# A change to a kernel

A Trainium2 kernel in raw Bass. Each change is traced through the code before it is run; then its result is given, and at the end why.

## The inputs

From the reference program:

~~~python
D_MODEL = 1024
BATCH = 1
SEQ = 256
DEPTH = 2
N_EVEN = (DEPTH + 1) // 2
N_ODD = DEPTH // 2
DIFF_HEADS = 4
DIFF_QK_DIM = 64
DIFF_V_DIM = 2 * DIFF_QK_DIM
ATTN_Q_BLOCK = 128
MOBA_HEADS = 4
MOBA_HEAD_DIM = 128
MOBA_BLOCK = 256
MOBA_TOPK = 3
MOBA_Q_CHUNK = 64
DIFF_QK_W = DIFF_HEADS * 2 * DIFF_QK_DIM
DIFF_V_W = DIFF_HEADS * DIFF_V_DIM
MOBA_W = MOBA_HEADS * MOBA_HEAD_DIM
HY_IN_W = 2 * DIFF_QK_W + DIFF_V_W + 3 * MOBA_W
HY_MIX_W = DIFF_V_W + MOBA_W
GLA_HEADS = 4
GLA_K_W = D_MODEL // 2
GLA_V_W = D_MODEL
GLA_DK = GLA_K_W // GLA_HEADS
GLA_DV = GLA_V_W // GLA_HEADS
GLA_GATE_RANK = 16
GLA_GATE_NORM = 16.0
GLA_CHUNK = 64
GLA_IN_W = 2 * GLA_K_W + 2 * GLA_V_W + GLA_GATE_RANK
D_FF = 4 * D_MODEL
ROPE_THETA = 10000.0
LN_EPS = 1e-5
RMS_EPS = 1e-5
DEEPNORM_ALPHA = (2 * DEPTH) ** 0.25
DEEPNORM_BETA = (8 * DEPTH) ** -0.25
N_MIXERS = 2
N_ATTN_LAYERS = (DEPTH + 1) // 2
N_POOL_LAYERS = DEPTH // 2
GRID_W = 64
EPS = 1e-6
HEAD_DIM = 64
N_KV_HEADS = 4
def setup_inputs(seed=0):
    out = dict(first_inputs(seed))
    for name, value in second_inputs(seed + 1).items():
        if name != "x":
            out[name + "_2"] = value
    return out
def setup_inputs(seed=0):
    import zlib
    import numpy as np
    out = dict(_drawn_inputs(seed))
    spreads = {}
    factors = {'diff_subln': 8.0,
     'gla_b_gate': 8.0,
     'gla_norm': 8.0,
     'attn_norm_2': 3.687,
     'attn_q_gain_2': 8.0,
     'attn_k_gain_2': 7.687,
     'xattn_norm_2': 7.551,
     'mem_norm_2': 5.282,
     'ffn_conv_b_2': 2.941}
    for name, (base, spread) in spreads.items():
        noise = np.random.default_rng([zlib.crc32(name.encode()), seed]).standard_normal(out[name].shape)
        drawn = base * np.exp(spread * noise) if base else spread * noise
        out[name] = jnp.asarray(drawn.astype(out[name].dtype))
    for name, factor in factors.items():
        out[name] = (out[name] * factor).astype(out[name].dtype)
    return out
~~~

## The kernel

This version passes the check below. Parts that the changes do not touch are left out, as marked.

~~~python
from contextlib import ExitStack
import numpy as np
import concourse.bass as bass
from concourse import mybir
from concourse.alu_op_type import AluOpType as ALU
ACT = mybir.ActivationFunctionType
AX = mybir.AxisListType.X
F32 = mybir.dt.float32
F32R = mybir.dt.float32r
BF16 = mybir.dt.bfloat16
U8 = mybir.dt.uint8
P = 128
D = 1024
T = 256
TT = T // P
# ... lines 16 to 33 left out
FT2 = D_FF2 // P
# ... lines 35 to 44 left out
A_NAT = 0
# ... lines 46 to 60 left out
def plan():
    Stage.slabs = Stage.frees = Stage.readies = 0
    st = {}
    st["hy_in"] = Stage(12, 12, 6)
    st["hy_out"] = Stage(4, 0, 2)
# ... lines 66 to 80 left out
PREPS = ["hy_in", "hy_out", "ffn0", "gla", "gla_out", "ffn1", "mem0", "qkv", "wo", "xq0", "xo0", "conv0", "mem1", "xq1", "xo1", "conv1"]
# ... lines 82 to 93 left out
def build(nc, d):
    st, S = plan()
    out = d["out"]
    with ExitStack() as ctx:
# ... lines 98 to 109 left out
        xn = sb("xn", [P, TT, D])
        arena = sb("arena", [P, A_ALL])
        qk = sb("qk", [P, 16, T])
# ... lines 113 to 122 left out
        cw = sb("cw", [P, 2, 4, 2 * FT2])
# ... lines 124 to 136 left out
        ps = [ctx.enter_context(nc.psum_tensor(f"ps{i}", [P, CH], F32)) for i in range(8)]
# ... lines 138 to 143 left out
        rope_m = table(C_ROPE_M, 128), table(C_ROPE_M + 256, 128)
        rope_x = table(C_ROPE_X, 64), table(C_ROPE_X + 128, 64)
        def ar(col, *dims):
            n = int(np.prod(dims))
            v = arena[:, col:col + n]
            if len(dims) == 2:
                v = v.rearrange("p (a b) -> p a b", b=dims[1])
            elif len(dims) == 3:
                v = v.rearrange("p (a b c) -> p a b c", b=dims[1], c=dims[2])
            return v
        xflat = xn[:, :, :].rearrange("p t d -> p (t d)")
        mem = qk[:, 0:8, :].rearrange("p a b -> p (a b)").rearrange("p (t d) -> p t d", t=TT)
        qk_hi = qk[:, 8:16, :].rearrange("p a b -> p (a b)")
        wup = qk_hi[:, 0:512]
        bgate = qk_hi[0:1, 512:1024]
        hlow = qk_hi[:, 1024:1280]
        kd = xn[:, 0, :].rearrange("p (t n) -> p t n", t=TT)
        maskbf, identbf = bfc[:, 0:P], bfc[:, P:2 * P]
# ... lines 162 to 168 stand in the diff
            return ps[b][:, :].rearrange("p (a t) -> p a t", t=T)
        def bank4(b):
            return ps[b][:, :].rearrange("p (a t) -> p a t", t=P)
        def slab_a(buf, slot):
            return buf[:, slot, :].rearrange("p (k n) -> p k n", n=CH)
        def slab_b(buf, slot):
            return buf[:, slot, :].rearrange("p (k n) -> p k n", n=T)
        def slab_dn(buf, slot):
            return buf[:, slot, :].rearrange("p (k n) -> p k n", n=D)
        def two(v, s):
            return v.rearrange("p h (n a s) -> p (h n) a s", a=2, s=s)
        raw_loaded = [sem(f"raw_loaded{i}") for i in range(RAWS)]
        wh_ready = sem("wh_ready")
        wl_ready = sem("wl_ready")
        slab_used = sem("slab_used")
        bank_free = sem("bank_free")
        bank_ready = sem("bank_ready")
        tr_done = sem("tr_done")
# ... lines 187 to 191 left out
        cw_loaded = sem("cw_loaded")
        cw_T = sem("cw_T")
        cw_done = sem("cw_done")
# ... lines 195 to 206 left out
        rope_done = sem("rope_done")
        blk_T = sem("blk_T")
        blk_act = sem("blk_act")
        blk_dve = sem("blk_dve")
# ... lines 211 to 215 left out
        moba_free = sem("moba_free")
# ... lines 217 to 252 left out
        HY_PAIRS = []
        for t in range(TT):
            HY_PAIRS += [("diff", t, h) for h in range(4)] + [("moba", t, j) for j in range(2)]
        QK_PAIRS = [("gqa", t, j) for t in range(TT) for j in range(8)]
        XA_PAIRS = [("x", t, j) for t in range(TT) for j in range(2)]
        Q_HY, Q_QK = 0, len(HY_PAIRS)
        Q_XA = [Q_QK + len(QK_PAIRS), Q_QK + len(QK_PAIRS) + len(XA_PAIRS)]
        SCALE = {"diff": 64 ** -0.5, "moba": 128 ** -0.5, "gqa": 64 ** -0.5, "x": 256 ** -0.5}
        HY_FILLS = [(None, 0), (None, 2), ("diff", 0), ("diff", 2)] + [(None, b) for b in (8, 10, 12, 14)]
        QK_FILLS = [("gqa", 0), ("gqa", 4)] + [(None, b) for b in (0, 2, 4, 6)]
        def cols(kind, j):
            return {"diff": 2 * j, "moba": 8 + 2 * j, "gqa": 2 * j, "x": 2 * j}[kind]
        def key_pairs(kind, j):
            if kind == "gqa":
                return qk[:, 8 + 2 * (j // 2):10 + 2 * (j // 2), :]
            if j < 2:
                return qk[:, 4 + 2 * j:6 + 2 * j, :]
            return xn[:, 1, :].rearrange("p (b t) -> p b t", t=T)[:, 2 * (j - 2):2 * (j - 2) + 2, :]
# ... lines 271 to 289 left out
        def _(sp):
            def load(s, src, view, i=None, step=0):
                if s >= RAWS:
                    sp.wait_ge(wl_ready, at(i, step, s - RAWS + 1))
                sp.dma_start(view(raw, s % RAWS), src).then_inc(raw_loaded[s % RAWS], 16)
# ... lines 295 to 327 left out
            for c, n0 in enumerate((0, 512, 1536, 2048, 1024, 2560)):
                load_a(st["hy_in"].s0 + 2 * c, d["hy_w_in"], n0)
            for c in range(2):
                load_a(st["hy_out"].s0 + 2 * c, d["hy_w_out"], c * CH)
# ... lines 332 to 356 left out
            for t in range(TT):
                sp.wait_ge(xn_ready, xn_count("final", t))
                sp.dma_start(out[0, t * P:(t + 1) * P, :], xn[:, t, :]).then_inc(out_done, 16)
            sp.wait_ge(out_done, 16 * TT)
        @block.gpsimd
        def _(pool):
# ... lines 363 to 365 left out
            def small(dst, src):
                nc.gpsimd.dma_start(dst, src).then_inc(small_loaded, 16)
# ... lines 368 to 372 left out
            def norm(name, nh, scale, eps, ln=False, col=0):
                for t in range(TT):
                    pool.wait_ge(var_ready, norm_count(name, t))
                    dst = rstd[:, t, col:col + nh]
                    src = mv[:, t, 1:2] if ln else var[:, t, col:col + nh]
                    step(nc.gpsimd.tensor_scalar(dst, src, scale, eps, ALU.mult, ALU.add))
# ... lines 379 to 396 left out
            for l in range(2):
                for a in range(4):
                    src = d["ffn_conv_w"][l, a] if a < 3 else d["ffn_conv_b"][l]
                    nc.gpsimd.dma_start(cw_rows[:, l, a, :], src.rearrange("(j f) -> j f", f=P)).then_inc(cw_loaded, 16)
            pool.wait_ge(rope_done, 4)
# ... lines 402 to 464 left out
        def _(act):
# ... lines 466 to 486 left out
                nc.scalar.activation(dst(0), ps[base + 2 * (k[0] % 2)][:, :], ACT.Copy).then_inc(bank_free, 1)
                act.wait_ge(slab_used, at(i, 2 * nstep, s + 2))
                nc.scalar.activation(dst(1), ps[base + 2 * (k[0] % 2) + 1][:, :], ACT.Copy).then_inc(bank_free, 1)
            def copy_b(stage, j, dst, scale=1.0, base=0):
                act.wait_ge(slab_used, stage.s0 + j + 1)
                nc.scalar.activation(dst, bank2(base + j % 4), ACT.Copy, scale=scale).then_inc(bank_free, 1)
            def splits(stage, a, b):
                for j in range(a, b):
                    split(stage.s0 + j + LOOKAHEAD)
            def rms_stats(src, w, v, ts=range(TT)):
                for t in ts:
                    act.wait_ge(w, v(t))
                    nc.scalar.activation(xn[:, t, :], src[:, t, :], ACT.Square, accum_out=var[:, t, 0:1]).then_inc(var_ready, 1)
            def ln_squares(l):
                for t in range(TT):
                    act.wait_ge(mean_ready, TT * l + t + 1)
                    nc.scalar.activation(ar(SQ_JUNK, TT, D)[:, t, :], X[:, t, :], ACT.Square, bias=nmean[:, t:t + 1], accum_out=var[:, t, 0:1])\
# ... lines 504 to 511 stand in the diff
                        for a in range(2):
                            kp = key_pairs(kind, n + a * (2 if kind == "gqa" else 1))
                            for u in range(2):
                                hs = slice(64 * u, 64 * u + 64)
                                ins = nc.scalar.activation(kp[hs, u, :], bank2(bank + f % 4)[hs, a, :], ACT.Copy)
                    else:
                        ins = nc.scalar.activation(qk[:, n:n + 2, :], bank2(bank + f % 4), ACT.Copy)
                    ins.then_inc(blk_act, 1)
            def softmax(pairs, q0):
                def copy_pT(q):
                    kind, t, j = pairs[q - q0]
                    if kind != "diff":
                        return
                    w = width(kind, t)
                    act.wait_ge(pT_ready, q + 1)
                    if q >= 2:
                        act.wait_ge(pv_done, q - 1)
                    nc.scalar.activation(ar(HY_PT, 2, CH)[:, q % 2, 0:w], ps[ring(kind) + q % 2][:, 0:w], ACT.Copy).then_inc(wT_copied, 1)
                for q, (kind, t, j) in enumerate(pairs, q0):
                    w = width(kind, t)
                    pa, pt = pbuf(kind)
                    c = cols(kind, j)
                    act.wait_ge(nb_ready, q + 1)
                    if q >= 2:
                        act.wait_ge(pT_ready, q - 1)
                    for u in range(2):
                        ins = nc.scalar.activation(ar(pa, 2, 2, T)[:, q % 2, u, 0:w], bank2((q - q0) % ring(kind))[:, u, 0:w], ACT.Exp,
                                                   bias=nb[:, t, c + u:c + u + 1],
                                                   scale=qsc[:, t, 0, c + u:c + u + 1] if kind == "gqa" else SCALE[kind],
                                                   accum_out=rs[:, t, c + u:c + u + 1])
                    ins.then_inc(exp_done, 1)
                    if q > q0:
                        copy_pT(q - 1)
# ... lines 545 to 565 left out
            def conv(name, l, base, cbase):
# ... lines 567 to 569 left out
                def mid(bank, dst, ft, i):
                    for a in range(2):
                        f = at(i, 8, ft + a)
                        ins = nc.scalar.activation(dst[:, a, :], bank2(bank)[:, a, :], ACT.Identity,
                                                   scale=cw[:, l, 1, bass.ds(f, 1)], bias=cw[:, l, 3, bass.ds(f, 1)])
                    ins.then_inc(conv_mid, 1)
                def group(g, i=None):
# ... lines 577 to 585 left out
                    mid(2 * (g % 2) + 1, cv[:, g % 2], FT2 + 2 * g, i)
# ... lines 587 to 593 left out
                    for g in range(1, 5):
                        group(g, i)
                for g in range(1 + 4 * n, CV_GROUPS):
                    group(g)
                splits(stage, 3 * CV_GROUPS - 2, 3 * CV_GROUPS)
            nc.scalar.dma_start(con[:, 0:C_ROPE_D], d["c_table"][:, 0:C_ROPE_D]).then_inc(con_loaded, 16)
            split(0)
            prep("hy_in")
            split(1), split(2)
            nc.scalar.dma_start(con[:, C_ROPE_D:C_ALL], d["c_table"][:, C_ROPE_D:C_ALL]).then_inc(rope_loaded, 16)
            g = st["hy_in"]
            with act.Fori(0, 3) as i:
                for c in range(2):
                    split(g.s0 + 2 * c + LOOKAHEAD, i, 4)
                    split(g.s0 + 2 * c + 1 + LOOKAHEAD, i, 4)
                    copy_a(g, (c, 2 * c), lambda t: ar(A_NAT, TT, 3072)[:, t, bass.ds(i * 1024 + c * CH, CH)], i, 2)
            act.wait_ge(cw_T, 1)
            nc.scalar.activation(cw[:, :, :, :].rearrange("p l a j -> p (l a j)"), ps[7][:, 0:16 * FT2], ACT.Copy).then_inc(cw_done, 1)
# ... lines 612 to 622 stand in the diff
            splits(st["hy_out"], 3, 4)
            ffn("ffn0", 0)
            ln_squares(0)
            prep("gla")
            splits(st["ffn0"], 2 * SQ_GROUPS - 1, 2 * SQ_GROUPS)
            g = st["gla"]
            splits(g, 0, 1)
            act.wait_ge(slab_used, g.s0 + 1)
            nc.scalar.activation(hlow, bank2(2)[:, 1, :], ACT.Copy).then_inc(bank_free, 1)
            def qk_copy(j):
                splits(g, 1 + j, 2 + j)
                act.wait_ge(slab_used, g.s0 + 2 + j)
                nc.scalar.activation(qk[:, 2 * j:2 * j + 2, :], bank2((3 + j) % 4 if j < 3 else 2), ACT.Copy,
                                     scale=P ** -0.5 if j < 2 else 1.0).then_inc(bank_free, 1)
            qk_copy(0)
            for t in range(TT):
                act.wait_ge(z_ready, t + 1)
                step(nc.scalar.activation(gTmp[:, t, :], ps[4 + t][:, :], ACT.Abs))
# ... lines 641 to 657 left out
            for k in range(8):
# ... lines 659 to 661 left out
                if k % 2:
                    c = k // 2
                    copy_a(g, (c, 5 + 2 * c), lambda t: ar(A_NAT, TT, 2048)[:, t, c * CH:(c + 1) * CH])
            for t in range(TT):
                rv = ar(A_NAT, TT, 2048)[:, t, D:2 * D]
# ... lines 667 to 671 left out
            for t in range(TT):
                act.wait_ge(go_ready, t + 1)
                for hp in range(2):
                    ins = nc.scalar.activation(xn[:, t, hp * CH:(hp + 1) * CH], ps[t + 2 * hp][:, :], ACT.Square)
# ... lines 676 to 694 left out
            splits(g, 0, 1)
            rms_stats(X, x_ready, x_at("ffn1"))
            for j in range(4):
                keys(0, j)
                splits(g, j + 1, j + 2)
            splits(g, 5, 6)
            mem_values(0, 0, 0)
            splits(g, 6, 8)
            mem_values(0, 1, 0)
            prep("qkv", 4)
            g = st["qkv"]
            nat = ar(A_NAT, TT, 1536)
            for c, (h0, nh) in enumerate(QK_HEADS):
                splits(g, 2 * c, 2 * c + 2)
                copy_a(g, (c, 2 * c), lambda t: nat[:, t, QKV_COLS[c]:QKV_COLS[c] + CH], base=4)
                for t in range(TT):
                    e = 2 * c + t
                    act.wait_ge(bank_free, g.f0 + 4 + e + 1)
# ... lines 713 to 719 stand in the diff
            splits_stats(st["wo"], "wo")
            for l in range(2):
                prep(f"xq{l}")
                if l == 0:
                    splits(st["wo"], 3, 4)
                g = st[f"xq{l}"]
                for j in range(4):
                    splits(g, j, j + 1)
                    copy_b(g, j, qk[:, 2 * j:2 * j + 2, :])
                splits(st[f"xo{l}"], 0, 1)
                softmax(XA_PAIRS, Q_XA[l])
                prep(f"xo{l}")
                splits_stats(st[f"xo{l}"], f"xo{l}")
                prep(f"conv{l}")
                splits(st[f"xo{l}"], 3, 4)
                if l == 0:
                    rms_stats(mem, mem_loaded, lambda t: 32)
                conv(f"conv{l}", l, 2 * SQ_GROUPS + CV_GROUPS * l, 0)
# ... lines 738 to 757 left out
        def _(dve):
# ... lines 759 to 770 left out
            def splits(stage, a, b):
                for j in range(a, b):
                    split(stage.s0 + j + LOOKAHEAD)
# ... lines 774 to 811 left out
            def ln_ffn(l, f):
                w = wait_ffn(st[f"ffn{l}"].s0 + 2 * SQ_GROUPS, f)
                gg, bb = gain(f"ln_ffn_g{l}"), gain(f"ln_ffn_b{l}")
                for t in range(TT):
# ... lines 816 to 824 left out
                    step(nc.vector.scalar_tensor_tensor(xn[:, t, :], X[:, t, :], nmean[:, t:t + 1], gg, ALU.add, ALU.mult))
                    sync()
                    dve.wait_ge(rstd_ready, norm_count(f"ln_ffn{l}", t))
                    nc.vector.scalar_tensor_tensor(X[:, t, :], xn[:, t, :], rstd[:, t, 0:1], bb, ALU.mult, ALU.add).then_inc(x_ready, 1)
# ... lines 829 to 841 left out
                return w
            def residual(c, t, wait_ct, base=0):
                cs = slice(c * CH, (c + 1) * CH)
                wait_ct(c, t)
                ins = nc.vector.tensor_tensor(X[:, t, cs], ps[base + 2 * c + t][:, :], X[:, t, cs], ALU.add)
                if c == 1:
                    ins.then_inc(x_ready, 1)
            def residual_rms(stage, name, gain_name):
                w = wait_a(stage)
                residual(0, 0, w), residual(1, 0, w)
                splits(stage, 1, 2)
                rms_apply(name, gain_name, ts=(0,))
                residual(0, 1, w)
                splits(stage, 2, 3)
                residual(1, 1, w)
                rms_apply(name, gain_name, ts=(1,))
            def rms_apply(name, gain_name, src=X, dst=xn, done=xn_ready, ts=range(TT)):
                gg = gain(gain_name)
# ... lines 860 to 867 stand in the diff
                        for a in range(2):
                            kp = key_pairs(kind, n + a * (2 if kind == "gqa" else 1))
                            for u in range(2):
                                hs = slice(64 * u, 64 * u + 64)
                                ins = nc.vector.tensor_copy(kp[hs, u, :], bank2(bank + f % 4)[hs, a, :])
                    else:
                        ins = nc.vector.tensor_copy(qk[:, n:n + 2, :], bank2(bank + f % 4))
                    ins.then_inc(blk_dve, 1)
            def softmax(pairs, q0, after):
                def post(q):
                    kind, t, j = pairs[q - q0]
                    w = width(kind, t)
                    if kind == "diff":
                        c = cols(kind, j)
                        p = ar(pbuf(kind)[0], 2, 2, T)[:, q % 2]
                        dve.wait_ge(exp_done, q + 1)
                        step(nc.vector.reciprocal(rr[:, t, c:c + 2], rs[:, t, c:c + 2]))
                        sync()
                        step(nc.vector.tensor_scalar(p[:, 1, 0:w], p[:, 1, 0:w], rr[:, t, c + 1:c + 2], lam[:, 2:3], ALU.mult, ALU.mult))
                        sync()
                        nc.vector.scalar_tensor_tensor(p[:, 0, 0:w], p[:, 0, 0:w], rr[:, t, c:c + 1], p[:, 1, 0:w],
                                                       ALU.mult, ALU.subtract).then_inc(diff_w, 1)
                    else:
                        dve.wait_ge(pT_ready, q + 1)
                        if q >= 2:
                            dve.wait_ge(pv_done, q - 1)
                        nc.vector.tensor_copy(ar(pbuf(kind)[1], 2, CH)[:, q % 2, 0:2 * w], ps[ring(kind) + q % 2][:, 0:2 * w]).then_inc(pT_copied, 1)
                for q, (kind, t, j) in enumerate(pairs, q0):
                    w = width(kind, t)
                    c = cols(kind, j)
                    dve.wait_ge(scores_ready, q + 1)
                    step(nc.vector.tensor_reduce(mx[:, t, c:c + 2], bank2((q - q0) % ring(kind))[:, :, 0:w], AX, ALU.max))
                    sync()
                    if kind == "gqa":
                        ins = nc.vector.tensor_tensor(nb[:, t, c:c + 2], mx[:, t, c:c + 2], qsc[:, t, 1, c:c + 2], ALU.mult)
                    else:
                        ins = nc.vector.tensor_scalar(nb[:, t, c:c + 2], mx[:, t, c:c + 2], -SCALE[kind], None, ALU.mult)
                    ins.then_inc(nb_ready, 1)
                    if q > q0:
                        post(q - 1)
                    if q >= q0 + 3:
                        after(q - q0 - 3)
                post(q0 + len(pairs) - 1)
                for k in range(len(pairs) - 3, len(pairs)):
                    after(k)
            def heads_out(dst, src, col, n, w, t):
                return nc.vector.tensor_tensor(dst.rearrange("p (h w) -> p h w", w=w), src.rearrange("p (h w) -> p h w", w=w),
# ... lines 915 to 947 left out
            def conv(name, l, base, cbase):
# ... lines 949 to 951 left out
                def taps(bank, dst, ft, e, i):
                    dve.wait_ge(conv_mid, at(i, 8, cbase + e + 1))
                    for a in range(2):
                        ins = nc.vector.scalar_tensor_tensor(dst[:, a, 1:T], bank2(bank)[:, a, 0:T - 1], cw[:, l, 0, bass.ds(at(i, 8, ft + a), 1)],
# ... lines 956 to 958 left out
                    for a in range(2):
                        ins = nc.vector.scalar_tensor_tensor(dst[:, a, 0:T - 1], bank2(bank)[:, a, 1:T], cw[:, l, 2, bass.ds(at(i, 8, ft + a), 1)],
                                                             dst[:, a, 0:T - 1], ALU.mult, ALU.add)
                    ins.then_inc(bank_free, 1)
                def group(g, i=None):
# ... lines 964 to 968 left out
                    taps(2 * (g % 2) + 1, cv[:, g % 2], FT2 + 2 * g, 2 * g + 1, i)
# ... lines 970 to 986 left out
            prep("hy_in")
            split(1), split(2)
            g = st["hy_in"]
            nat = ar(A_NAT, TT, 3072)
# ... lines 991 to 1003 left out
                step(nc.vector.tensor_tensor(ropeg[:, 2 * k, :, :], rope_x[0], gk.unsqueeze(1).to_broadcast([P, TT, 64]), ALU.mult))
                for a in range(2):
                    def half(v, b):
                        return v.rearrange("p t (x b h) -> p (t x) b h", b=2, h=16)[:, :, b, :]
                    gs = gk.rearrange("p (x b h) -> p x b h", b=2, h=16)[:, :, 1 - a, :]
                    for t in range(TT):
                        so = ropeg[:, 2 * k + 1, t, :].rearrange("p (x b h) -> p x b h", b=2, h=16)[:, :, a, :]
                        si = rope_x[1][:, t, :].rearrange("p (x b h) -> p x b h", b=2, h=16)[:, :, a, :]
                        step(nc.vector.tensor_tensor(so, si, gs, ALU.mult))
            step(nc.vector.tensor_scalar(subln[:, :], subln[:, :], 1.0 - LAMBDA_INIT, None, ALU.mult))
            splits(g, 4, 6)
            dve.wait_ge(bank_free, g.f0 + 4 + 4)
            for t in range(TT):
                rope(nat[:, t, 0:1024], xn[:, 0, :], 16, 32, rope_d[0][:, t, :], rope_d[1][:, t, :]).then_inc(rope_done, 1)
                dve.wait_ge(rope_done, t + 1)
            splits(g, 6, 10)
            dve.wait_ge(bank_free, g.f0 + 4 + 8)
# ... lines 1021 to 1027 stand in the diff
            step(nc.vector.tensor_scalar(lam[:, 2:3], lam[:, 2:3], LAMBDA_INIT, None, ALU.add))
            blocks(0, HY_FILLS)
            def moba_out(t):
                dve.wait_ge(pv_done, Q_HY + 6 * t + 6)
# ... lines 1032 to 1038 stand in the diff
                    .then_inc(var_ready, 1)
            for t in range(TT):
                if t:
                    moba_out(t)
                dve.wait_ge(rstd_ready, t + 1)
                dst = xn[:, t, 0:CH].rearrange("p (h w) -> p h w", w=P)
                step(nc.vector.tensor_tensor(dst, bank4(out_bank("diff", t, 0)), rstd[:, t, 0:4].unsqueeze(2).to_broadcast([P, 4, P]), ALU.mult))
                sync()
                nc.vector.tensor_tensor(dst, dst, subln[:, :].unsqueeze(1).to_broadcast([P, 4, P]), ALU.mult).then_inc(xn_ready, 1)
                prep("hy_out", ts=(t,))
                if t == 0:
                    splits(st["hy_out"], 0, 1)
            ln_mix(0, st["hy_out"])
            prep("ffn0")
            splits(st["hy_out"], 3, 4)
            ffn("ffn0", 0)
            ln_ffn(0, 0)
            prep("gla")
# ... lines 1057 to 1066 left out
            def decayed(lv):
                s = (LEVELS + [P])[lv - 1]
                z2, e2 = two(ar(GL_Z, 2, 4, T)[:, lv % 2], s), two(gE[:, lv % 2], s)
                q2, k2 = two(qk[:, 0:4, :], s), two(qk[:, 4:8, :], s)
# ... lines 1071 to 1088 left out
            for t in range(TT):
                rv = ar(A_NAT, TT, 2048)[:, t, D:2 * D].rearrange("p (h w) -> p h w", w=T)
# ... lines 1091 to 1093 left out
            for t in range(TT):
                dve.wait_ge(sq_done, TT + t + 1)
                nc.vector.tensor_reduce(var[:, t, 0:4], xn[:, t, :].rearrange("p (h w) -> p h w", w=T), AX, ALU.add).then_inc(var_ready, 1)
            for t in range(TT):
                dve.wait_ge(rstd_ready, norm_count("gla_heads", t))
                for hp in range(2):
                    step(nc.vector.tensor_tensor(xn[:, t, hp * CH:(hp + 1) * CH].rearrange("p (h w) -> p h w", w=T), bank2(t + 2 * hp),
# ... lines 1101 to 1103 left out
                nc.vector.tensor_tensor(xn[:, t, :], xn[:, t, :], ar(A_NAT, TT, 2048)[:, t, D:2 * D], ALU.mult).then_inc(xn_ready, 1)
# ... lines 1105 to 1119 left out
            nat = ar(A_NAT, TT, 1536)
# ... lines 1121 to 1125 left out
            def axial(c, t):
                h0, nh = QK_HEADS[c]
                k = 2 if c == 0 else 0
                x = nat[:, t, 64 * h0:64 * (h0 + nh)]
# ... lines 1130 to 1142 left out
            splits(g, 0, 2)
            for t in range(TT):
                head_sums(0, t)
            for t in range(TT):
                x3 = nat[:, t, D:D + 256].rearrange("p (h w) -> p h w", w=64)
                dve.wait_ge(rstd_ready, norm_count("qk_k", t))
                step(nc.vector.tensor_tensor(x3, x3, rstd[:, t, 16:20].unsqueeze(2).to_broadcast([P, 4, 64]), ALU.mult))
                sync()
                x, tmp = axial(0, t)
                kdt = kd[:, t, :].rearrange("p (g u w) -> p g u w", u=2, w=64)
                for u in range(2):
                    ins = nc.vector.tensor_tensor(kdt[:, :, u, :], x.rearrange("p (g w) -> p g w", w=64),
                                                  tmp.rearrange("p (g w) -> p g w", w=64), ALU.add)
                ins.then_inc(rope_done, 1)
            for c in (1, 2):
                splits(g, 2 * c, 2 * c + 2)
                for t in range(TT):
                    dve.wait_ge(bank_free, g.f0 + 4 + 2 * c + t + 1)
# ... lines 1161 to 1169 stand in the diff
                step(nc.vector.tensor_scalar(qsc[:, t, 1, :], rstd[:, t, 0:16], -SCALE["gqa"], None, ALU.mult))
            sync()
            def qk_heads(t):
                dve.wait_ge(pv_done, Q_QK + 8 * t + 8)
                step(nc.vector.reciprocal(rr[:, t, 0:16], rs[:, t, 0:16]))
                sync()
                heads_out(xn[:, t, 0:CH], ps[out_bank("gqa", t, 0)][:, :], 0, 8, 64, t)
                heads_out(xn[:, t, CH:D], ps[out_bank("gqa", t, 4)][:, :], 8, 8, 64, t).then_inc(xn_ready, 1)
            softmax(QK_PAIRS, Q_QK, lambda k: qk_heads(0) if k == 7 else None)
            prep("wo", ts=(0,))
            splits(st["wo"], 0, 1)
            qk_heads(1)
            prep("wo", ts=(1,))
            residual_rms(st["wo"], "xattn0", "xattn_norm0")
            for l in range(2):
                prep(f"xq{l}")
                if l == 0:
                    splits(st["wo"], 3, 4)
                splits(st[f"xq{l}"], 0, 4)
                def xa_after(k):
# ... lines 1190 to 1193 left out
                    ins = heads_out(xn[:, t, j * CH:(j + 1) * CH], ps[4 + 2 * t + j][:, :], 2 * j, 2, T, t)
                    if j == 1:
                        ins.then_inc(xn_ready, 1)
                softmax(XA_PAIRS, Q_XA[l], lambda k: None)
# ... lines 1198 to 1205 left out
                if l == 0:
                    rms_apply("mem1", "mem_norm1", mem, mem, mem_normed)
                    dve.wait_ge(cw_done, 1)
# ... lines 1209 to 1215 left out
                if l == 0:
# ... lines 1217 to 1221 left out
                    for t in range(TT):
                        for c in range(2):
                            cs = slice(c * CH, (c + 1) * CH)
                            dve.wait_ge(py_ready, 2 * t + c + 1)
                            step(nc.vector.tensor_tensor(xn[:, t, cs], ps[2 * t + c][:, :], gs[:, cs], ALU.mult))
                            sync()
                            ins = nc.vector.tensor_tensor(X[:, t, cs], X[:, t, cs], xn[:, t, cs], ALU.add)
# ... lines 1229 to 1234 left out
        def _(pe):
            def slab(s, i=None, step=0):
                pe.wait_ge(wl_ready, at(i, step, s + 1))
            def prep(src, w, v, base=0, warm=0, ts=range(TT)):
                for t in ts:
                    if t:
                        stay_warm(warm, 4)
                    pe.wait_ge(w, v(t))
                    for half in range(2):
                        for k in range(4):
                            c = (4 * half + k) * P
                            ins = nc.tensor.transpose(ps[base + t + 2 * half][:, k * P:(k + 1) * P], src[:, t, c:c + P], ident)
                        ins.then_inc(tr_done, 1)
            def stay_warm(n, bank):
                for _ in range(n):
                    nc.tensor.matmul(ps[bank][:, :], zero_bf[:, 0:P], zero_bf[:, :], start=True, stop=True)
# ... lines 1251 to 1272 left out
            def project_out(stage, src, w, v):
                for t in range(TT):
                    ts = slice(t * P, (t + 1) * P)
                    prep(src, w, v, ts=(t,))
# ... lines 1277 to 1293 left out
            def slab_up(s, bank, tiles=(0, 1), i=None, step=0, stage=None):
                slab(s, i, step)
                wa, wb = slab_b(wh, s % RING), slab_b(wl, s % RING)
                for a in tiles:
                    o = bank2(bank)[:, a, :]
# ... lines 1299 to 1356 left out
            def conv(name, base):
                stage = st[name]
                s0 = stage.s0
                def up(g, i=None):
                    s = s0 + 3 * g - 1 if g else s0
                    for a in range(2):
                        pe.wait_ge(bank_free, at(i, 8, stage.f0 + 2 * g + a + 1))
                        slab_up(s + a, 2 * (g % 2) + a, i=i, step=12, stage=None if g or a else stage)
                def down(g, i=None, last=False):
                    pe.wait_ge(hid_lo, at(i, 4, base + g + 1))
                    slab_down(s0 + 3 * g + 4 if not last else s0 + 3 * g + 2, g % 2, i, 12, last)
                open_down()
                up(0)
                n = (CV_GROUPS - 1) // 4
                with pe.Fori(0, n) as i:
                    for g in range(1, 5):
                        up(g, i)
                        down(g - 1, i)
                for g in range(1 + 4 * n, CV_GROUPS):
# ... lines 1376 to 1395 stand in the diff
                    pe.wait_ge(bank_free, st[f"xq{Q_XA.index(q - j)}"].f0 + 4 + 2 * (j + 1))
                ts = slice(t * P, (t + 1) * P)
                both = bank2(bank)[:, :, 0:w]
                if kind in ("diff", "moba"):
                    nc.tensor.matmul(bank2(bank)[:, :, ts], identbf, maskbf.unsqueeze(1).to_broadcast([P, 2, P]), start=True, stop=False, skip_group_check=True)
                if kind == "diff":
                    ins = nc.tensor.matmul(both, qk[:, j, ts], key_pairs(kind, j)[:, :, 0:w], start=False, stop=True, skip_group_check=True)
                elif kind == "gqa":
                    ins = nc.tensor.matmul(both, qk[:, j, ts], key_pairs(kind, j), start=True, stop=True)
                else:
                    for u in range(2):
                        o = bank2(bank)[:, u, 0:w]
                        if kind == "moba":
                            ins = nc.tensor.matmul(o, qk[:, 8 + 2 * j + u, ts], qk[:, 12 + 2 * j + u, 0:w], start=False, stop=True, skip_group_check=True)
                        else:
                            for k in range(2):
                                b = 2 * (2 * j + u) + k
                                ins = nc.tensor.matmul(o, qk[:, b, ts], xk[:, b, :], start=(k == 0), stop=(k == 1))
# ... lines 1414 to 1429 left out
            def values(q, kind, t, j, v):
# ... lines 1431 to 1435 left out
                if kind == "moba" and t:
                    pe.wait_ge(moba_free, 1)
                if kind == "gqa" and t and j >= 4:
                    pe.wait_ge(xn_ready, xn_count("qk_heads", 0))
                bank = ps[out_bank(kind, t, j)]
                for u in range(1 if kind == "diff" else 2):
                    h = j if kind == "diff" else 2 * j + u
                    if kind == "diff":
                        o, vc, vw = bank[:, j * P:(j + 1) * P], 2048 + j * P, P
                    elif kind == "moba":
                        o, vc, vw = bank[:, h * P:(h + 1) * P], 2560 + h * P, P
                    elif kind == "gqa":
                        o, vc, vw = bank[:, (h % 8) * 64:(h % 8 + 1) * 64], 1280 + (h // 4) * 64, 64
                    else:
                        o, vc, vw = bank[:, u * T:(u + 1) * T], h * T, T
# ... lines 1451 to 1463 left out
                    if k:
                        values(q0 + k - 1, *pairs[k - 1], v)
                values(q0 + len(pairs) - 1, *pairs[-1], v)
            def x_at(name):
                return lambda t: x_count(name, t)
            def xn_at(name):
                return lambda t: xn_count(name, t)
            pe.wait_ge(pool_init, 2)
            stay_warm(14, 4)
            pe.wait_ge(con_loaded, 16)
            prep(X, x_loaded, lambda t: 16)
            stay_warm(14, 4)
            with pe.Fori(0, 3) as i:
                for c in range(2):
                    chunk_a(st["hy_in"], c, 2 * c, i, 2)
            pe.wait_ge(cw_loaded, 16 * 8)
            for l in range(2):
                for a in range(4):
# ... lines 1482 to 1493 stand in the diff
            prep(X, x_ready, x_at("mix0"), warm=14)
            ffn("ffn0", 0)
            stay_warm(10, 0)
            prep(X, x_ready, x_at("ffn0"), warm=10)
            g = st["gla"]
            slab_up(g.s0, 2, tiles=(1,), stage=g)
            slab_up(g.s0 + 1, 3)
            pe.wait_ge(gla_small, 32)
            pe.wait_ge(pool_init, 3)
            pe.wait_ge(bank_free, g.f0 + 5)
            for t in range(TT):
                nc.tensor.matmul(ps[4 + t][:, :], one_row[:, :], bgate, start=True, stop=False)
                nc.tensor.matmul(ps[4 + t][:, :], hlow[:, t * P:(t + 1) * P], wup, start=False, stop=True).then_inc(z_ready, 1)
            slab_up(g.s0 + 2, 0)
            slab_up(g.s0 + 3, 1)
            for t in range(TT):
                pe.wait_ge(g_ready, t + 1)
                for h in range(4):
# ... lines 1512 to 1514 left out
            def level(lv):
# ... lines 1516 to 1523 left out
                for t in range(1 if lv == 8 else TT):
# ... lines 1525 to 1527 left out
                    for h in range(4):
                        o = bank4(4 + 2 * (lv % 2) + t)[:, h, :]
                        if lv == 0:
                            ins = nc.tensor.matmul(o, qk[:, 4 + h, ts], qk[:, h, ts], start=True, stop=True)
# ... lines 1532 to 1540 left out
            vv = ar(A_NAT, TT, 2048)
# ... lines 1542 to 1548 left out
                    if t == 1:
                        nc.tensor.matmul(o, ar(GL_A01, 4, P)[:, h, :], vv[:, 0, h * T:(h + 1) * T], start=True, stop=False)
                    ins = nc.tensor.matmul(o, att[:, t, h, :], vv[:, t, h * T:(h + 1) * T], start=(t == 0), stop=True)
                ins.then_inc(go_ready, 1)
            stay_warm(18, 4)
            project_out(st["gla_out"], xn, xn_ready, xn_at("gla_heads"))
            prep(X, x_ready, x_at("mix1"), warm=14)
            ffn("ffn1", SQ_GROUPS)
            def keys(l):
                prep(mem, mem_normed, lambda t: 2 * l + t + 1)
                g = st[f"mem{l}"]
                for j in range(4):
                    slab_up(g.s0 + j, j, stage=None if j else g)
            def mem_values(l, base):
                for c in range(2):
                    chunk_a(st[f"mem{l}"], c, 4 + 2 * c, free=st[f"mem{l}"].f0 + 4, base=base)
            keys(0)
            mem_values(0, 0)
# ... lines 1567 to 1578 stand in the diff
                g = st[f"xq{l}"]
                prep(xn, xn_ready, xn_at(f"xattn{l}"), warm=0 if l else 14)
                for j in range(4):
                    slab_up(g.s0 + j, j, stage=None if j else g)
                attention(XA_PAIRS, Q_XA[l], ar(XA_V, TT, D))
                project_out(st[f"xo{l}"], xn, xn_ready, xn_at(f"x_heads{l}"))
                prep(xn, xn_ready, xn_at(f"ffn{l}"), warm=14)
                conv(f"conv{l}", 2 * SQ_GROUPS + CV_GROUPS * l)
                if l == 0:
                    keys(1)
                    M = ar(PO_M, TT, 4 * T)
                    pe.wait_ge(pool_loaded, 32)
                    for t in range(TT):
                        pe.wait_ge(xn_ready, xn_count("pool", t))
                    for ct in range(KT):
                        for t in range(TT):
                            lo, hi = (0, P + POOL_REACH) if t == 0 else (P - POOL_REACH, T)
                            ins = nc.tensor.matmul(bank2(4 + ct // 2)[:, ct % 2, lo:hi], xn[:, t, ct * P:(ct + 1) * P],
# ... lines 1597 to 1673 left out
~~~

## The check

Each version is built for the chip and then run in the instruction-level simulator with its race detector on. The run must end, and the outputs must be finite and agree with the reference within bounds. A version can fail by a data race, a semaphore race, a deadlock, NaN or inf, wrong values, a read of memory that it has not written, or a refusal by the build. The simulator fills memory that was never written with NaN and refuses most reads of bytes that still belong to an earlier tile. The race detector takes semaphore waits and drains, with what follows from them, as order. Queue order serves between TensorE's matmuls and transposes, except in the row-tile case below; on another engine it does not order a compute instruction's write after an earlier compute instruction's read, whatever the distance. It also counts as data races, when nothing orders them, two engines on one PSUM bank and 32-partition quadrant, reads included; two matmuls from different row tiles of one tiling mode into one bank and quadrant; and two Pool instructions in which different Q7 cores both read or both write the same 16 partitions, the cores being counted from each operand's start partition. A wait on an engine's compute instruction covers its earlier compute instructions. Most reads of SBUF or PSUM bytes last written under another tensor's name are refused, padding included.

## Change 1, to the kernel above

~~~diff
--- before.py
+++ after.py
@@ -162,7 +162,7 @@
         lam_in = ar(HY_PT, 4, 64)
         xk = ar(XA_K, KT, T)
         mix = qk[:, 0:8, :]
-        cw_rows = qk[0:2 * FT2, 0:4, :].rearrange("p a b -> p (a b)").rearrange("p (l a f) -> p l a f", l=2, f=P)
+        cw_rows = xn[0:2 * FT2, 1, :].rearrange("p (l a f) -> p l a f", l=2, f=P)
         gE = xflat.rearrange("p (e h t) -> p e h t", e=2, t=T)
         gTmp = xflat[:, 1024:2048].rearrange("p (t n) -> p t n", t=TT)
         def bank2(b):
@@ -504,8 +504,8 @@
                         .then_inc(var_ready, 1)
             def x_at(name):
                 return lambda t: x_count(name, t)
-            def blocks(base, fills, bank=4):
-                for f in range(0, len(fills), 2):
+            def blocks(base, fills, bank=4, fs=None):
+                for f in fs or range(0, len(fills), 2):
                     kind, n = fills[f]
                     act.wait_ge(blk_T, base + f + 1)
                     if kind:
@@ -612,11 +612,11 @@
             act.wait_ge(lam_sum, 1)
             nc.scalar.activation(lam[:, 0:2], lam[:, 2:4], ACT.Exp).then_inc(lam_exp, 1)
             blocks(0, HY_FILLS)
-            splits(st["hy_out"], 0, 1)
             softmax(HY_PAIRS, Q_HY)
             for t in range(TT):
                 act.wait_ge(pv_done, Q_HY + 6 * t + 4)
                 nc.scalar.activation(ar(HY_SQ, TT, CH)[:, t, :], ps[out_bank("diff", t, 0)][:, :], ACT.Square).then_inc(sq_done, 1)
+            splits(st["hy_out"], 0, 1)
             prep("hy_out")
             splits(st["hy_out"], 1, 3)
             prep("ffn0")
@@ -713,7 +713,9 @@
                     if e >= 2:
                         act.wait_ge(var_ready, norm_count("qk_k", 0) + e - 2)
                     nc.scalar.activation(ar(QK_SQ, 2, CH)[:, e % 2, 0:64 * nh], nat[:, t, 64 * h0:64 * (h0 + nh)], ACT.Square).then_inc(sq_done, 1)
-            blocks(8, QK_FILLS, 0)
+                if c == 1:
+                    blocks(8, QK_FILLS, 0, (0,))
+            blocks(8, QK_FILLS, 0, (2, 4))
             splits(st["wo"], 0, 1)
             softmax(QK_PAIRS, Q_QK)
             prep("wo")
@@ -860,8 +862,8 @@
                 for t in ts:
                     dve.wait_ge(rstd_ready, norm_count(name, t))
                     nc.vector.scalar_tensor_tensor(dst[:, t, :], src[:, t, :], rstd[:, t, 0:1], gg, ALU.mult, ALU.mult).then_inc(done, 1)
-            def blocks(base, fills, bank=4):
-                for f in range(1, len(fills), 2):
+            def blocks(base, fills, bank=4, fs=None):
+                for f in fs or range(1, len(fills), 2):
                     kind, n = fills[f]
                     dve.wait_ge(blk_T, base + f + 1)
                     if kind:
@@ -1021,7 +1023,6 @@
             for t in range(TT):
                 rope(nat[:, t, 1024:2048], xn[:, 0, :], 8, 64, rope_m[0][:, t, :], rope_m[1][:, t, :]).then_inc(rope_done, 1)
                 dve.wait_ge(rope_done, 2 + t + 1)
-            splits(g, 10, 12)
             dve.wait_ge(lam_exp, 1)
             step(nc.vector.tensor_tensor(lam[:, 2:3], lam[:, 0:1], lam[:, 1:2], ALU.subtract))
             sync()
@@ -1032,7 +1033,12 @@
                 step(nc.vector.reciprocal(rr[:, t, 8:12], rs[:, t, 8:12]))
                 sync()
                 return heads_out(xn[:, t, CH:D], ps[out_bank("moba", t, 0)][:, :], 8, 4, P, t)
-            softmax(HY_PAIRS, Q_HY, lambda k: moba_out(0).then_inc(moba_free, 1) if k == 5 else None)
+            def beside_hy(k):
+                if k in (0, 2):
+                    splits(st["hy_in"], 10 + k // 2, 11 + k // 2)
+                if k == 5:
+                    moba_out(0).then_inc(moba_free, 1)
+            softmax(HY_PAIRS, Q_HY, beside_hy)
             for t in range(TT):
                 dve.wait_ge(sq_done, t + 1)
                 nc.vector.tensor_reduce(var[:, t, 0:4], ar(HY_SQ, TT, CH)[:, t, :].rearrange("p (h w) -> p h w", w=P), AX, ALU.add)\
@@ -1161,9 +1167,11 @@
                     dve.wait_ge(rope_done, 4 + 2 * (c - 1) + t + 1)
                     x, tmp = axial(c, t)
                     nc.vector.tensor_tensor(x, x, tmp, ALU.add).then_inc(rope_done, 1)
+                if c == 1:
+                    blocks(8, QK_FILLS, 0, (1,))
                 for t in range(TT):
                     head_sums(c, t)
-            blocks(8, QK_FILLS, 0)
+            blocks(8, QK_FILLS, 0, (3, 5))
             for t in range(TT):
                 dve.wait_ge(rstd_ready, norm_count("qk_q1", t))
                 step(nc.vector.tensor_scalar(qsc[:, t, 0, :], rstd[:, t, 0:16], SCALE["gqa"], None, ALU.mult))
@@ -1376,20 +1384,24 @@
                     up(g)
                     down(g - 1)
                 down(CV_GROUPS - 1, last=True)
-            def blocks(base, fills, src, w, v, warm=0, bank=4):
+            def blocks(base, fills, src, w, v, warm=0, warm_at=0, bank=4, fs=None):
                 ea = (base + 1) // 2
-                for f in range(len(fills)):
-                    if f == 2:
-                        stay_warm(warm, bank + 3)
+                fs = fs or range(len(fills))
+                for f in fs:
+                    if f == warm_at:
+                        stay_warm(warm, 3 if bank == 4 else 7)
                     pe.wait_ge(w, v(f))
+                    if base == 0 and f == 3:
+                        pe.wait_ge(cw_done, 1)
                     if f >= 4:
                         pe.wait_ge(blk_act if f % 2 == 0 else blk_dve, ea + (f - 4) // 2 + 1)
                     for a in range(2):
                         for t in range(TT):
                             ins = nc.tensor.transpose(bank2(bank + f % 4)[:, a, t * P:(t + 1) * P], src(2 * f + a, t), ident)
                     ins.then_inc(blk_T, 1)
-                pe.wait_ge(blk_act, ea + (len(fills) + 1) // 2)
-                pe.wait_ge(blk_dve, ea + len(fills) // 2)
+                if fs[-1] == len(fills) - 1:
+                    pe.wait_ge(blk_act, ea + (len(fills) + 1) // 2)
+                    pe.wait_ge(blk_dve, ea + len(fills) // 2)
             def scores(q, bank, kind, t, j):
                 w = width(kind, t)
                 if kind == "x" and t == 0:
@@ -1482,12 +1494,10 @@
                     c = (4 * l + a) * 2 * FT2
                     ins = nc.tensor.transpose(ps[7][:, c:c + 2 * FT2], cw_rows[:, l, a, :], con[0:2 * FT2, C_IDENT:C_IDENT + 2 * FT2])
             ins.then_inc(cw_T, 1)
-            stay_warm(14, 4)
-            pe.wait_ge(cw_done, 1)
             nat = ar(A_NAT, TT, 3072)
             pe.wait_ge(kz_ready, 1)
             pe.wait_ge(maskbf_ready, 2)
-            blocks(0, HY_FILLS, lambda b, t: nat[:, t, b * P:(b + 1) * P], rope_done, lambda f: 2 if f < 4 else 4)
+            blocks(0, HY_FILLS, lambda b, t: nat[:, t, b * P:(b + 1) * P], rope_done, lambda f: 2 if f < 4 else 4, warm=12, warm_at=4)
             attention(HY_PAIRS, Q_HY, nat)
             stay_warm(6, 0)
             project_out(st["hy_out"], xn, xn_ready, xn_at("hy_heads"))
@@ -1567,12 +1577,16 @@
             prep(xn, xn_ready, xn_at("attn"), base=4)
             pe.wait_ge(bank_free, st["mem0"].f0 + 10)
             stay_warm(16, 0)
+            nat = ar(A_NAT, TT, 1536)
+            def qk_blocks(fs, warm=0):
+                blocks(8, QK_FILLS, lambda b, t: kd[:, t, b * P:(b + 1) * P] if b < 4 else nat[:, t, (b - 4) * P:(b - 3) * P],
+                       rope_done, lambda f: 4 + 2 * (f // 2 + 1), warm=warm, warm_at=4, bank=0, fs=fs)
             for c in range(3):
+                if c == 2:
+                    qk_blocks(range(2))
                 chunk_a(st["qkv"], c, 2 * c, base=4)
-            nat = ar(A_NAT, TT, 1536)
             pe.wait_ge(kz_ready, 2)
-            blocks(8, QK_FILLS, lambda b, t: kd[:, t, b * P:(b + 1) * P] if b < 4 else nat[:, t, (b - 4) * P:(b - 3) * P],
-                   rope_done, lambda f: 4 + 2 * (f // 2 + 1), warm=12, bank=0)
+            qk_blocks(range(2, 6), warm=12)
             attention(QK_PAIRS, Q_QK, nat)
             project_out(st["wo"], xn, xn_ready, xn_at("qk_heads"))
             for l in range(2):
~~~

### Trace

1. Hunks in order.
- `cw_rows`: the conv-row landing area moves from `qk[0:2*FT2, 0:4, :]` to `xn[0:2*FT2, 1, :]`.
- ACT `blocks`: gains `fs`.
- ACT hy: `splits(st["hy_out"], 0, 1)` moves behind softmax and the squares.
- ACT qkv: fill 0 is copied after c == 1, fills 2 and 4 later.
- DVE `blocks`: gains `fs`.
- DVE hy: `splits(g, 10, 12)` leaves its place, and `beside_hy` does slabs 10 and 11 at k = 0 and 2.
- DVE qkv: fill 1 at c == 1, fills 3 and 5 later.
- PE `blocks`: `fs`, `warm_at`, warm banks 3 or 7, the `cw_done` wait at f == 3, and final waits only for the last fill.
- PE hy: the warm-up and the early `cw_done` wait are removed, and warm=12 comes at fill 4.
- PE qkv: fills 0 and 1 go before chunk 2, while `kz_ready` 2 is waited after it.

2. Shape of the new `cw_rows`. The view has 2 * 4 * 128 = 1024 columns, and `xn[:, 1, :]` has D = 1024. `ps[7][:, 0:16 * FT2]` must fit 512 columns, so 2*FT2 is at most 64 partitions, starting at 0. DMA writes it in fp32 and TensorE reads it from SBUF. The shape is legal.

3. Who else uses `xn[:, 1, :]` in this phase? `rope` takes `xn[:, 0, :]` as scratch, which is disjoint. `key_pairs` for diff j = 2, 3 returns `xn[:, 1, :]` blocks 0:2 and 2:4. Fill 3 is `("diff", 2)`, so DVE writes heads 2 and 3 there. Its copy follows blk_T = 4. PE issued that after the `cw` transposes and after `cw_done`, and a wait on an instruction covers earlier ones. The fill's copy therefore does not race with the transpose reads.

4. Does that copy replace every byte? `kp[hs, u, :]` with hs = 0:64 for u = 0 and 64:128 for u = 1 writes only half of each pair. The score matmul reads `key_pairs(kind, j)[:, :, 0:w]` over all 128 partitions. The other halves, partitions 64:128 of u = 0 and 0:64 of u = 1, must already hold zeros. PE waits `kz_ready` 1 before the fills, so a zeroing of these keys exists. It must cover `xn` partitions 0:64 at u = 1 for j = 2 and 3, columns 256:512 and 768:1024.

5. Those bytes lie partly inside the new landing area. `xn` row 1, columns 256:512, holds l = 0, a = 2 and 3; columns 768:1024 hold l = 1, a = 2 and 3. The eight conv DMAs write partitions 0:2*FT2 there. Before the change the landing area was `qk` blocks 0:4, and diff keys 0 and 1 were in blocks 4:8, so the zeroing and the conv rows never met. Now they do.

6. Can the zeroing come after the transposes? The order needed is DMA, `cw_loaded` 128, PE transposes, `cw_T` 1, zeroing, `kz_ready` 1. The zeroing line itself is left out. On ACT the printed run from `act.wait_ge(cw_T, 1)` goes straight to the `cw` copy, then `lam_sum`, the Exp and `blocks`, with no memset. On DVE everything after the ropes up to `blocks` is printed and has none. DVE's hidden lines 991 to 1003 stand before the ropes. On Pool the code issues the eight DMAs, then `pool.wait_ge(rope_done, 4)`, then hidden lines. The diff adds no wait on any of these engines.

7. Would Pool's `rope_done` 4 give that order? The second pair of ropes waits for `g.f0 + 4 + 8`, eight bank copies of twelve. PE's cw transposes come after the whole `Fori(0, 3)`, the last chunks included, and after `cw_loaded`. So `rope_done` 4 does not follow the transposes, nor the landing of the DMAs. A zeroing placed behind it writes `xn[:, 1]` against both the DMA write and the PE read.

8. The other place is before the DMAs. Then a DMA lands over the zeros, with issue order not being completion order if the memset's semaphore is not waited. Even with that order, conv weights would stay in the halves that must be zero and scores of diff heads 2 and 3 would be wrong. Only a hidden `cw_T` wait before the zeroing would save it, and old code had no need of one, since its conv rows shared nothing with the keys.

9. Was the move needed for fills 0 and 1? ACT fill 0 writes `qk[:, 0:2]` and DVE fill 1 writes `qk[:, 2:4]`, both after blk_T increments that stand behind the cw transposes on PE. No read of the old place was endangered.

10. PSUM in hy. The cw output sits in ps[7] and fill 3 uses bank 4 + 3 = 7; the new `cw_done` wait precedes it. Warm matmuls at f = 4 write ps[3]; PE has waited `blk_act` only after them, but fill 3 waited `cw_done`, which ACT raises after its last chunk copies from banks 2 and 3. That closes ps[3].

11. Qkv fills. Fills 0 and 1 use banks 0 and 1 and wait `rope_done` 6, raised by the two `kd` additions. DVE reaches those after chunk 0, so PE does not wait on chunk 2 in a circle. ACT copies fill 0 on blk_T 9 and DVE fill 1 on blk_T 10, both issued before chunk 2. Fills 2 and 3 wait `rope_done` 8, from c = 1; fills 4 and 5 wait 10. Warm in ps[7] comes after chunk 1 was copied, by the rope chain. No cycle appears.

12. The gqa key copies of fills 0 and 1 now precede PE's `kz_ready` 2 wait. If the zeroing of `qk` blocks 8:16 covers whole blocks, those copies lose their order with it. Its extent is left out, so this stays a second exposure.

13. Moved splits. Slabs 10 and 11 are done once each, at q = 3 and q = 5 of twelve pairs, before hy_out's slab 0 on DVE. ACT's hy_out split is later in its own queue but in unchanged slab order. PE needs neither during attention, so no circular wait is seen.

14. Weighing: the overlap of conv rows with zero halves of diff keys 2 and 3 is met first, in the hy phase. The likeliest form is an unordered pair on `xn[:, 1]`, zeroing against the conv DMA or the PE transposes. Wrong scores are the alternative if the zeroing is fully ordered before the DMAs, and a hidden wait is the only way through. The forecast is a data race.

Verdict before the run: it fails with a data race (chance of passing: 30 in 100).

### Result

The version failed with a data race.

~~~text
RaceCondition: Single-core race (core 0)
WRITE(xn) without proper synchronization with prior op WRITE(xn) which is Pool instruction #10, but this WRITE is only synchronized with Pool instructions through #4. The current op is SDMA packets on SWDGE queue 0 (qPoolDynamic) engines 0,1,2,3,4,5,6,7,8,9,10,11,12,13,14 (#6 on engine 0).
Prior Instruction I-597 :  PL Memset out=[dt.float32@xn_set+1024:[[2048, 128], [1, 512]]] mode=Const constant=0 
Current Instruction I-606 :  PL DMACopy out=[dt.float32@xn_set+1024:[[2048, 44], [1, 128]]] in=[dt.float32@in_ffn_conv_w_set:[[128, 44], [1, 128]]] queue=qPoolDynamic mode=Copy oob_is_err=True cce_op=AluOpType.bypass single_packet=False ant_dge_precooked=False  update:S[cw_loaded]+=16
~~~

## Trying a fix

Steps 5 and 8 found it: I-597, Pool instruction #10, zeros 512 columns from xn+1024; I-606, synchronized only through #4, lands 44 rows of 128 there. A wait would leave step 8's wrong scores, so `cw_rows` returns to `qk`. Step 12's `kz_ready` exposure is closed too.

~~~diff
--- before.py
+++ after.py
@@ -163,5 +163,5 @@
         xk = ar(XA_K, KT, T)
         mix = qk[:, 0:8, :]
-        cw_rows = xn[0:2 * FT2, 1, :].rearrange("p (l a f) -> p l a f", l=2, f=P)
+        cw_rows = qk[0:2 * FT2, 0:4, :].rearrange("p a b -> p (a b)").rearrange("p (l a f) -> p l a f", l=2, f=P)
         gE = xflat.rearrange("p (e h t) -> p e h t", e=2, t=T)
         gTmp = xflat[:, 1024:2048].rearrange("p (t n) -> p t n", t=TT)
@@ -1584,7 +1584,7 @@
             for c in range(3):
                 if c == 2:
+                    pe.wait_ge(kz_ready, 2)
                     qk_blocks(range(2))
                 chunk_a(st["qkv"], c, 2 * c, base=4)
-            pe.wait_ge(kz_ready, 2)
             qk_blocks(range(2, 6), warm=12)
             attention(QK_PAIRS, Q_QK, nat)
~~~

The conv rows land in `qk` blocks 0:4 again, away from the zeroed keys; fills 0 and 1 overwrite them only after `blk_T` increments behind the cw transposes. The `kz_ready` 2 wait now precedes both gqa key fills. Its producer is left out: if it needs chunk 2's results, PE deadlocks, but it likely comes earlier. Another fault among the moved fills or splits could still have been hidden; the printed waits show none. Chance of passing: 80 in 100.

The patched version passed the check.

The run confirms that conv rows in `qk` cure the race; the patched version was not run on a chip. It keeps the fill and split overlaps. Hunk 2 adds order that the message never asked for: no run tested it alone, and "closed too" guesses at left-out `kz_ready` lines. "A wait would leave" wrong scores is true only of the DMA waiting; zeroing after the transposes, as in step 8, would also do.

## Why change 1 failed

The check's rule decides: semaphore waits and drains make order, and Pool's queue order gives none between a memset and a later DMA. Before the change the two shared no bytes: the conv rows landed in `qk`, and this memset writes `xn`.

A chip would be harmed too (not run): a DMA of `a` = 2 or 3 that lands last leaves weights that the scores read. I-606 itself carries `a` = 0, whose columns fill 3 later overwrites on those partitions.

The trace in hindsight. The forecast was right. Steps 4 and 5 decided it, and step 8's order, zeroing before the DMAs without a wait, is the one the message shows; step 7's placement behind `rope_done` 4 is not.

Step 8, "Only a hidden `cw_T` wait before the zeroing would save it", is false: a wait on `cw_done`, raised by the copy that follows `act.wait_ge(cw_T, 1)`, would give the same order.

Steps 1 and 13 misname the moved work as slabs 10 and 11. `splits` calls `split(stage.s0 + j + LOOKAHEAD)`, so 10 and 11 are call indices and the slabs lie `LOOKAHEAD` further on. PE reads `hy_in`'s own slabs 10 and 11 in its `Fori`, before attention.

Steps 6 to 8 rested on left-out Pool lines; the message settles the engine and the order of issue. Step 12 stays open. The patched version waits for `kz_ready` 2 before both early fills, so its run does not show whether that was needed. The producers of `kz_ready` and `rstd_ready` are left out; if the zeroing is ordered before `rstd_ready` is raised for `qk_k`, `rope_done` 6 already carries the order to PE.

To carry over. When a change moves a DMA landing buffer into bytes that other code writes or keeps zeroed, find those writes and check their order with the DMA and with the reads of the landed data, and whether zeros there must outlive that data.
